# A change to a kernel

A Trainium2 kernel in raw Bass. Each change is traced through the code before it is run; then its result is given, and at the end why.

## The inputs

From the reference program:

~~~python
D_MODEL = 2048
BATCH = 1
SEQ = 256
DEPTH = 2
CHUNK = 64
Q_BLOCK = 128
ROPE_THETA = 10000.0
EPS = 1e-6
NEG_INF = -1e30
N_BRANCH = 4
BRANCH_WIDTH = 512
A_GROUPS = 4
A_GROUP_W = 128
A_WIDTH = A_GROUPS * A_GROUP_W
A_BLOCK = 128
B_HEADS = 4
B_Q_RANK = 512
B_KV_RANK = 256
B_NOPE = 128
B_ROPE = 64
B_V = 128
B_WIDTH = B_HEADS * B_V
C_HEADS = 4
C_HEAD_DIM = 128
C_WIDTH = C_HEADS * C_HEAD_DIM
C_IDX_HEADS = 8
C_IDX_DIM = 64
C_TOPK = 256
D_HEADS = 8
D_KV_HEADS = 2
D_HEAD_DIM = 64
D_WIDTH = D_HEADS * D_HEAD_DIM
D_WINDOW = 128
D_WINDOW_CHUNKS = D_WINDOW // CHUNK
IN_WIDTH = sum(w for _, w in IN_SPLITS)
kernel_name = "chunk_causal_hybrid_gated_parallel_mixers"
_drawn_inputs = setup_inputs
def setup_inputs(seed: int = 0) -> dict:
    key = jax.random.key(seed)
    ks = jax.random.split(key, 16)
    f32 = jnp.float32
    def nrm(k, shape, scale):
        return jax.random.normal(k, shape, f32) * scale
    return {
        "x": nrm(ks[0], (BATCH, SEQ, D_MODEL), 1.0),
        "pre_norm_g": 1.0 + nrm(ks[1], (DEPTH, D_MODEL), 0.02),
        "w_in": nrm(ks[2], (DEPTH, D_MODEL, IN_WIDTH), D_MODEL ** -0.5),
        "a_ln_g": 1.0 + nrm(ks[3], (DEPTH, A_WIDTH), 0.02),
        "a_w_s": nrm(ks[4], (DEPTH, A_GROUPS, A_BLOCK, A_BLOCK), A_BLOCK ** -0.5),
        "a_b_s": 1.0 + nrm(ks[5], (DEPTH, A_GROUPS, A_BLOCK), 0.02),
        "b_q_norm_g": 1.0 + nrm(ks[6], (DEPTH, B_Q_RANK), 0.02),
        "b_kv_norm_g": 1.0 + nrm(ks[7], (DEPTH, B_KV_RANK), 0.02),
        "b_w_uq": nrm(ks[8], (DEPTH, B_Q_RANK, B_HEADS, B_NOPE + B_ROPE), B_Q_RANK ** -0.5),
        "b_w_ukv": nrm(ks[9], (DEPTH, B_KV_RANK, B_HEADS, B_NOPE + B_V), B_KV_RANK ** -0.5),
        "c_ik_norm_g": 1.0 + nrm(ks[10], (DEPTH, C_IDX_DIM), 0.02),
        "d_sinks": nrm(ks[11], (DEPTH, D_HEADS), 0.5),
        "w_branch": nrm(ks[12], (DEPTH, N_BRANCH, BRANCH_WIDTH, D_MODEL), BRANCH_WIDTH ** -0.5),
        "w_out": nrm(ks[13], (DEPTH, D_MODEL, D_MODEL), D_MODEL ** -0.5),
        "post_norm_g": 1.0 + nrm(ks[14], (DEPTH, D_MODEL), 0.02),
    }
def setup_inputs(seed=0):
    import zlib
    import numpy as np
    out = dict(_drawn_inputs(seed))
    spreads = {}
    factors = {'a_ln_g': 3.243, 'a_b_s': 2.791, 'b_q_norm_g': 8.0, 'b_kv_norm_g': 6.114, 'd_sinks': 8.0}
    for name, (base, spread) in spreads.items():
        noise = np.random.default_rng([zlib.crc32(name.encode()), seed]).standard_normal(out[name].shape)
        drawn = base * np.exp(spread * noise) if base else spread * noise
        out[name] = __import__('jax').numpy.asarray(drawn.astype(out[name].dtype))
    for name, factor in factors.items():
        out[name] = (out[name] * factor).astype(out[name].dtype)
    return out
~~~

## The kernel

This version passes the check below. Parts that the changes do not touch are left out, as marked.

~~~python
from contextlib import ExitStack
import numpy as np
import concourse.bass as bass
from concourse import mybir
F32 = mybir.dt.float32
F32R = mybir.dt.float32r
BF16 = mybir.dt.bfloat16
I32 = mybir.dt.int32
ALU = mybir.AluOpType
ACT = mybir.ActivationFunctionType
AX_X = mybir.AxisListType.X
P = 128
DEPTH, SEQ, D_MODEL = 2, 256, 2048
TT = SEQ // P
KT = D_MODEL // P
CHUNK = 64
N_BRANCH, BW = 4, 512
BKT = BW // P
A_GROUPS = 4
B_HEADS, B_NOPE, B_ROPE, B_V = 4, 128, 64, 128
B_Q_RANK, B_KV_RANK = 512, 256
QW = B_NOPE + B_ROPE
KVW = B_NOPE + B_V
C_HEADS, C_DIM = 4, 128
I_HEADS, I_DIM = 8, 64
N_SEL = SEQ // 4
D_HEADS, D_KV, D_DIM = 8, 2, 64
EPS = 1e-6
NEG = -1e30
TAKEN = -3e38
COL = {}
# ... lines 32 to 37 left out
MIX = _at
KC = 2
NW = 512
MG = 12
MW = MIX // MG
SLOTS = 4
CPG = KT // KC
NG = D_MODEL // NW
GATES = N_BRANCH * NG
LATENT_AT = 9
LATENT = 8
CPB = BKT // KC
CG = CPG + CPB
# ... lines 51 to 53 left out
CHUNKS = OUT0 + NG * CPG
assert MW * MG == MIX and CHUNKS % SLOTS == 0 and LATENT0 % SLOTS == 0 and MW % 2 == 0
LAT_GROUPS = 4
DR_GATE = MG + LAT_GROUPS
DR_OUT = DR_GATE + GATES
DRAINS = DR_OUT + NG
PAIRS = 2
GELU_C, GELU_S = 0.044715, float(np.sqrt(2.0 / np.pi))
PE_STEPS = ([f"hT{b}" for b in range(8)] +
# ... lines 63 to 65 left out
ACT_STEPS = (["gains"] + [f"hT{b}" for b in range(8)] +
             ["ss", "gelu", "zA", "B1", "zB", "yA", "B3k", "B3q", "B4", "zC", "B5", "zD", "yB",
              "C1", "C2", "C3", "C4", "C5", "C6", "yC", "D1", "D2", "D4", "D3", "D5", "yD",
              "M0", "M1", "M2"] + [f"sq{n}{t}" for n in range(4) for t in range(2)])
DVE_STEPS = (["hT0", "hT1", "xn1", "hT2", "hT3", "xn2", "hT4", "hT5", "xn3", "hT6", "hT7", "rn",
# ... lines 71 to 74 left out
POOL_STEPS = ["mask", "gelu", "kr", "q", "c", "d"]
class Steps:
    def __init__(self, sem, names):
        self.sem, self.names, self.n = sem, names, 0
    def did(self, name):
        assert self.names[self.n] == name, (self.names[self.n], name)
        self.n += 1
        return self.sem, 1
    def at(self, layer, name):
        return layer * len(self.names) + (self.names.index(name) + 1)
def trunk(nc, x, pre_norm_g, w_in, a_ln_g, a_w_s, a_b_s, b_q_norm_g, b_kv_norm_g, b_w_uq, b_w_ukv,
          c_ik_norm_g, d_sinks, w_branch, w_out, post_norm_g, tables, masks, out):
    with ExitStack() as ctx:
        def sb(name, shape, dt=F32):
            return ctx.enter_context(nc.sbuf_tensor(name, shape, dt))
        def sem(name):
            return ctx.enter_context(nc.semaphore(name))
        wide = sb("wide", [P, TT, D_MODEL])
        area = sb("area", [P, TT, D_MODEL])
        lhs = sb("lhs", [P, 2, KT, SEQ], F32R)
        yT = sb("yT", [P, 2, 2, BKT, SEQ], F32R)
# ... lines 96 to 98 left out
        proj = sb("proj", [P, TT, MIX])
        gate = sb("gate", [P, TT, NW])
        turned = sb("turned", [P, 12 * SEQ])
        tmp = sb("tmp", [P, 2, NW])
        gains = sb("gains", [P, 1352])
        tabs = sb("tabs", [P, 512])
        mask = sb("mask", [P, 3, SEQ], BF16)
        sel = sb("sel", [P, TT, SEQ], BF16)
        gcols = sb("gcols", [P, 40])
        gcol = sb("gcol", [P, KT])
        bcol = sb("bcol", [P, A_GROUPS])
        ms = sb("ms", [P, 4])
        rn = sb("rn", [P, TT])
        rn_half = sb("rn_half", [P, TT])
        rs = sb("rs", [P, 4])
        half = sb("half", [P, 4], I32)
        nt = sb("nt", [P, 4])
        mh = sb("mh", [P, 4])
        ss = sb("ss", [P, TT])
        sq = sb("sq", [P, TT, NG])
        bn = sb("bn", [P, TT, 6])
        mv = sb("mv", [P, TT, 2])
        mx = sb("mx", [P, TT, 8])
        nmx = sb("nmx", [P, TT, 8])
        ex = sb("ex", [P, TT, 8])
        sums = sb("sums", [P, TT, 8])
        rinv = sb("rinv", [P, TT, 8])
        iw = sb("iw", [P, TT, I_HEADS])
        top = sb("top", [P, 8])
        ps = ctx.enter_context(nc.psum_tensor("ps", [P, 8, 512], F32))
        consts_loaded, x_stored, out_stored = sem("consts_loaded"), sem("x_stored"), sem("out_stored")
        head_ready = sem("head_ready")
        masks_loaded = sem("masks_loaded")
        wide_cleared, out_ready = sem("wide_cleared"), sem("out_ready")
        raw_loaded = [sem(f"raw_loaded{s}") for s in range(SLOTS)]
        hi_done, lo_done, mm_done = sem("hi_done"), sem("lo_done"), sem("mm_done")
        act_drained, dve_drained = sem("act_drained"), sem("dve_drained")
        aw_loaded, gains_loaded, post_loaded = sem("aw_loaded"), sem("gains_loaded"), sem("post_loaded")
        res_loaded = [sem(f"res_loaded{n}") for n in range(NG)]
        gcols_turned = sem("gcols_turned")
        dve_link, pool_link = sem("dve_link"), sem("pool_link")
        dve_waited, pool_waited = sem("dve_waited"), sem("pool_waited")
        pe_s, act_s = Steps(sem("pe_steps"), PE_STEPS), Steps(sem("act_steps"), ACT_STEPS)
        dve_s, pool_s = Steps(sem("dve_steps"), DVE_STEPS), Steps(sem("pool_steps"), POOL_STEPS)
# ... lines 143 to 148 left out
        g_ln, g_q, g_kv, g_ik, sink = (gains[:, 0:512], gains[:, 512:1024], gains[:, 1024:1280],
                                       gains[:, 1280:1344], gains[:, 1344:1352])
        def part(name, w, t=slice(None)):
            return proj[:, t, COL[name]:COL[name] + w]
        gelu_arg = wide[:, :, 0:2 * BW]
        lat_q = wide[:, :, 0:B_HEADS * QW]
        lat_kv = wide[:, :, 768:768 + B_HEADS * KVW]
        a_w = wide[:, :, 1792:2048]
        q_rope = wide[:, :, 1792:2048]
        idx_score, idx_work = proj[:, :, 512:768], proj[:, :, 1024:1280]
        ik_twice, kr_twice = proj[:, :, 1280:1408], proj[:, :, 1408:1536]
        dk_twice = proj[:, :, COL["b_ckv"]:COL["b_ckv"] + 256]
        prob, probT = area[:, 0], area[:, 1]
        post_g = proj[:, 0, 0:D_MODEL]
        gain_rows = proj[0:40, 0, 0:P]
        mask_rows = proj[:, 1, 0:3 * SEQ].rearrange("p (i s) -> p i s", i=3)
        def rows(at, n):
            return turned[:, at * SEQ:(at + n) * SEQ].rearrange("p (k s) -> p k s", k=n)
# ... lines 167 to 170 left out
        def bank(b, a=0, n=512):
            return ps[:, b, a:a + n]
        def wslot(buf, slot, n):
            return buf[:, slot, 0:n]
        def w_width(j):
            if LATENT0 <= j < LATENT0 + LATENT // 2:
                return KC * (B_HEADS * QW // 2)
            if LATENT0 + LATENT // 2 <= j < LATENT0 + LATENT:
                return B_HEADS * KVW // 2
            if j < GATE0:
                return KC * MW
            return KC * NW
        def load_residual(eng, src, n):
            c = slice(n * NW, (n + 1) * NW)
            eng.dma_start(area[:, :, c], src[0].rearrange("(t p) d -> p t d", p=P)[:, :, c]).then_inc(res_loaded[n], 16)
        block = ctx.enter_context(nc.Block())
        @block.sync
        def _(sp):
            load_residual(sp, x, 0)
            sp.dma_start(tabs[:], tables).then_inc(consts_loaded, 16)
            sp.dma_start(gain_rows[0:DEPTH * KT], pre_norm_g.rearrange("l (k p) -> (l k) p", p=P)).then_inc(consts_loaded, 16)
            sp.dma_start(gain_rows[DEPTH * KT:40], a_b_s.rearrange("l g p -> (l g) p")).then_inc(consts_loaded, 16)
            def load(l, j, slot, src, n):
                sp.wait_ge(lo_done, l * CHUNKS + j + 1)
                dst = wslot(raw, slot, n)
                k = src.shape[1]
                sp.dma_start(dst.rearrange("p (k n) -> p k n", k=k), src).then_inc(raw_loaded[slot], 16)
            def of(w, l, k0, nk, c0, n):
                return w[bass.ds(l, 1), k0 * P:(k0 + nk) * P, bass.ds(c0, n)].rearrange("a (k p) n -> p (a k) n", p=P)
            with nc.sync.Fori(0, DEPTH, 1) as l:
                def mix_groups(g0, n, j0):
                    with nc.sync.Fori(0, n, 1) as g:
                        for c in range(CPG):
                            load(l, j0 + c + g * CPG, c % SLOTS, of(w_in, l, KC * c, KC, g0 * MW + g * MW, MW), KC * MW)
# ... lines 205 to 221 left out
                with nc.sync.Fori(0, GATES // 2, 1) as g2:
                    for h in range(2):
                        for c in range(CG):
                            j = GATE0 + h * CG + c + g2 * (2 * CG)
                            if c < CPG:
                                src = of(w_in, l, KC * c, KC, g2 * (2 * NW) + (MIX + h * NW), NW)
                            else:
                                k0 = KC * (c - CPG)
                                src = w_branch[bass.ds(l, 1), bass.ds(g2 // 2, 1), k0 * P:(k0 + KC) * P,
                                               bass.ds((g2 % 2) * (2 * NW) + h * NW, NW)].rearrange(
                                    "a b (k p) n -> p (a b k) n", p=P)
                            load(l, j, (GATE0 + h * CG + c) % SLOTS, src, KC * NW)
                sp.wait_ge(dve_s.sem, dve_s.at(l, "yD"))
                sp.wait_ge(x_stored, l * (NG * 16) + NG * 16)
                for n in range(NG):
                    load_residual(sp, out, n)
                with nc.sync.Fori(0, NG, 1) as g:
                    for c in range(CPG):
                        load(l, OUT0 + c + g * CPG, c % SLOTS, of(w_out, l, KC * c, KC, g * NW, NW), KC * NW)
            for n in range(NG):
                c = slice(n * NW, (n + 1) * NW)
                if n == 0:
                    sp.wait_ge(head_ready, 2 * DEPTH + 2)
                else:
                    sp.wait_ge(out_ready, n)
                sp.dma_start(out[0].rearrange("(t p) d -> p t d", p=P)[:, :, c], wide[:, :, c]).then_inc(out_stored, 16)
            sp.wait_ge(out_stored, NG * 16)
        @block.gpsimd
        def _(pool):
            links = [0]
            POOL_LINKS = 30
            def link(ins):
                links[0] += 1
                ins.then_inc(pool_link, 1)
                pool.wait_ge(pool_link, l * POOL_LINKS + links[0])
            def rope(dst, src, cos, sin, t, heads, d, copies=1, step=None):
                def halves(ap):
                    return ap.rearrange("p (h e d) -> p h e d", h=heads, e=2)
                hd = d // 2
                a = tmp[:, 0, 0:heads * d].rearrange("p (h e d) -> p h e d", h=heads, e=2)
                b = tmp[:, 1, 0:heads * d].rearrange("p (h e d) -> p h e d", h=heads, e=2)
                c4 = cos[:, t].unsqueeze(1).unsqueeze(1).to_broadcast([P, heads, 2, hd])
                s3 = sin[:, t].unsqueeze(1).to_broadcast([P, heads, hd])
                pool.tensor_tensor(a, src, c4, ALU.mult)
                pool.tensor_tensor(b[:, :, 0], src[:, :, 1], s3, ALU.mult)
                link(pool.tensor_tensor(b[:, :, 1], src[:, :, 0], s3, ALU.mult))
                for i in range(copies):
                    pool.tensor_tensor(dst[i][:, :, 0], a[:, :, 0], b[:, :, 0], ALU.subtract)
                    last = pool.tensor_tensor(dst[i][:, :, 1], a[:, :, 1], b[:, :, 1], ALU.add)
                return last
            def split_heads(ap, heads):
                return ap.rearrange("p (h e d) -> p h e d", h=heads, e=2)
            pool.memset(tmp[:, 0, 0:8], 0.0).then_inc(lo_done, SLOTS)
            pool.memset(tmp[:, 0, 8:16], 0.0).then_inc(act_drained, PAIRS)
            pool.memset(tmp[:, 0, 16:24], 0.0).then_inc(dve_drained, PAIRS)
            pool.memset(wide[:, 0], 0.0).then_inc(wide_cleared, 1)
            with nc.gpsimd.Fori(0, DEPTH, 1) as l:
                pool.wait_ge(hi_done, l * CHUNKS + 1)
                n = w_width(0)
                pool.tensor_tensor(wslot(w_lo, 0, n), wslot(raw, 0, n), wslot(w_hi, 0, n).bitcast(F32),
                                   ALU.subtract).then_inc(lo_done, 1)
                def store(n):
                    c = slice(n * NW, (n + 1) * NW)
                    if n == 0:
                        pool.wait_ge(head_ready, l * 2 + 2)
                    else:
                        pool.wait_ge(dve_s.sem, dve_s.at(l, f"xn{n}"))
                    pool.sem_inc(pool_waited, 1)
                    pool.dma_start(out[0].rearrange("(t p) d -> p t d", p=P)[:, :, c], wide[:, :, c]).then_inc(x_stored, 16)
                store(0)
                pool.dma_start(mask_rows, masks).then_inc(masks_loaded, 16)
# ... lines 293 to 298 left out
                pool.wait_ge(pe_s.sem, pe_s.at(l, "hT7"))
                pool.wait_ge(act_s.sem, act_s.at(l, "ss"))
                pool.wait_ge(x_stored, l * (NG * 16) + NG * 16)
                for t in range(TT):
                    pool.dma_start(a_w[:, t].rearrange("p (g s) -> p g s", g=2),
# ... lines 304 to 310 left out
                pool.sem_inc(pool_waited, 1)
                link(pool.tensor_scalar(gelu_arg, gelu_arg, GELU_C, 1.0, ALU.mult, ALU.add))
                pool.tensor_tensor(gelu_arg, gelu_arg, uv, ALU.mult).then_inc(*pool_s.did("gelu"))
                pool.wait_ge(dve_s.sem, dve_s.at(l, "A2"))
# ... lines 315 to 358 left out
                pool.wait_ge(dve_s.sem, dve_s.at(l, "yD"))
                pool.dma_start(post_g, post_norm_g[bass.ds(l, 1)].to_broadcast([P, D_MODEL])).then_inc(post_loaded, 16)
            assert links[0] == POOL_LINKS, links[0]
        @block.scalar
        def _(act):
            def split(l, j, jn=None):
                jn = j if jn is None else jn
                n, s = w_width(jn), jn % SLOTS
                act.wait_ge(raw_loaded[s], (l * CHUNKS + (j - s)) * (16 // SLOTS) + 16)
                act.wait_ge(mm_done, l * CHUNKS + j + 1)
                act.activation(wslot(w_hi, s, n), wslot(raw, s, n), ACT.Copy).then_inc(hi_done, 1)
            def splits(l, a, b):
                for j in range(a, b):
                    split(l, j)
            def drain(l, q, dst, seen, scale=1.0):
                act.wait_ge(mm_done, l * CHUNKS + seen + 1 + SLOTS)
                act.activation(dst, bank((q % 2) * 2, 0, dst.shape[-1]), ACT.Copy, scale=scale).then_inc(act_drained, 1)
            def turned_hi(l, name, b, dst, scale=1.0, last=True):
                act.wait_ge(pe_s.sem, pe_s.at(l, name))
                ins = act.activation(dst, bank(b), ACT.Copy, scale=scale)
                if last:
                    ins.then_inc(*act_s.did(name))
            def softmax(t, heads, b0, at, scale):
                width = P * (t + 1)
                per = 512 // width
                for h in range(heads):
                    last = act.activation(prob[:, at + h * width:at + (h + 1) * width],
                                          bank(b0 + h // per, (h % per) * width, width), ACT.Exp,
                                          bias=nmx[:, t, h:h + 1], scale=scale, accum_out=sums[:, t, h:h + 1])
                return last
            def half_tanh(name, part_name):
                act.activation(gate[:], part(part_name, BW), ACT.Tanh, scale=0.5).then_inc(*act_s.did(name))
            def evac(dst, b, a=0, n=512):
                return act.activation(dst, bank(b, a, n), ACT.Copy)
            act.wait_ge(res_loaded[0], 16)
            for n in range(1, NG):
                load_residual(act, x, n)
            act.wait_ge(gcols_turned, 2)
            with nc.scalar.Fori(0, DEPTH, 1) as l:
                def input_hi(b):
                    act.wait_ge(pe_s.sem, pe_s.at(l, f"hT{b}"))
                    for i in range(2):
                        k = 2 * b + i
                        last = act.activation(lhs[:, 0, k], bank(4 + b % 4, i * SEQ, SEQ), ACT.Copy, scale=gcol[:, k:k + 1])
                    last.then_inc(*act_s.did(f"hT{b}"))
                act.activation(gcol[:], gcols[:, bass.ds(l * KT, KT)], ACT.Copy)
                act.activation(bcol[:], gcols[:, bass.ds(l * A_GROUPS + DEPTH * KT, A_GROUPS)], ACT.Copy).then_inc(*act_s.did("gains"))
                splits(l, 0, 1)
                act.wait_ge(act_s.sem, act_s.at(l, "gains"))
                input_hi(0)
                input_hi(1)
                splits(l, 1, 3)
                input_hi(2)
                input_hi(3)
                splits(l, 3, 5)
                input_hi(4)
                input_hi(5)
                splits(l, 5, 7)
                input_hi(6)
                input_hi(7)
                splits(l, 7, 8)
                act.activation(area[:, 0], wide[:, 0], ACT.Square, accum_out=ss[:, 0:1])
                act.activation(area[:, 1], wide[:, 1], ACT.Square, accum_out=ss[:, 1:2]).then_inc(*act_s.did("ss"))
                act.wait_ge(dve_s.sem, dve_s.at(l, "rn"))
                with nc.scalar.Fori(0, 2, 1) as i:
                    for h in range(2):
                        j0 = (1 + h) * CPG
                        for c in range(4):
                            split(l, i * (2 * CPG) + (j0 + c), j0 + c)
                        act.wait_ge(mm_done, (l * CHUNKS + (j0 + SLOTS)) + i * (2 * CPG))
                        act.activation(proj[:, 0, bass.ds(i * (2 * MW) + h * MW, MW)], bank(h * 2, 0, MW), ACT.Copy,
                                       scale=rn[:, 0:1]).then_inc(act_drained, 1)
                        for c in range(4, CPG):
                            split(l, i * (2 * CPG) + (j0 + c), j0 + c)
                rn_of_tile = rn[:, 0:1]
                def col(g):
                    return proj[:, 0, g * MW:(g + 1) * MW]
                j = 5 * CPG
                splits(l, j, j + 4)
                drain(l, 4, col(4), j - 1, rn_of_tile)
                splits(l, j + 4, j + 5)
                act.wait_ge(pool_s.sem, pool_s.at(l, "gelu"))
                act.activation(gelu_arg, gelu_arg, ACT.Tanh, scale=GELU_S).then_inc(*act_s.did("gelu"))
                splits(l, j + 5, j + 8)
                half_tanh("zA", "a_z")
                for g in (6, 7, 8):
                    j = g * CPG
                    splits(l, j, j + 4)
# ... lines 447 to 496 left out
                for G in range(GATES):
# ... lines 498 to 504 left out
                    if G > 0:
                        act.wait_ge(mm_done, l * CHUNKS + (j - 3) + 1 + SLOTS)
                        if G == 1:
                            act.wait_ge(dve_s.sem, dve_s.at(l, "zD"))
                        else:
                            act.wait_ge(dve_drained, l * DRAINS + DR_GATE + G - 1 + PAIRS)
                        for t in range(TT):
# ... lines 512 to 589 left out
                def out_squares(n):
                    act.wait_ge(mm_done, l * CHUNKS + OUT0 + (n + 1) * CPG + SLOTS)
                    b0 = (n % 2) * 2
                    act.activation(gate[:, 0], bank(b0), ACT.Square, accum_out=sq[:, 0, n:n + 1]).then_inc(*act_s.did(f"sq{n}0"))
                    act.wait_ge(dve_s.sem, dve_s.at(l, f"og{n}"))
                    act.activation(gate[:, 1], bank(b0 + 1), ACT.Square, accum_out=sq[:, 1, n:n + 1]).then_inc(*act_s.did(f"sq{n}1"))
                for n in range(1, NG):
                    j = OUT0 + n * CPG
                    splits(l, j, j + 4)
                    out_squares(n - 1)
                    splits(l, j + 4, j + 8)
                act.wait_ge(pe_s.sem, pe_s.at(l, "out3"))
                act.activation(gate[:, 0], bank(2), ACT.Square, accum_out=sq[:, 0, 3:4]).then_inc(*act_s.did("sq30"))
                act.wait_ge(mm_done, (l + 1) * CHUNKS + SLOTS)
                act.activation(gate[:, 1], bank(3), ACT.Square, accum_out=sq[:, 1, 3:4]).then_inc(*act_s.did("sq31"))
                assert act_s.n == len(ACT_STEPS)
        @block.vector
        def _(dve):
            links = [0]
            DVE_LINKS = 133
            def link(ins):
                links[0] += 1
                ins.then_inc(dve_link, 1)
                dve.wait_ge(dve_link, l * DVE_LINKS + links[0])
            def own_wait():
                dve.sem_inc(dve_waited, 1)
            def split(l, j, jn=None):
                jn = j if jn is None else jn
                n, s = w_width(jn), jn % SLOTS
                dve.wait_ge(hi_done, l * CHUNKS + j + 1)
                dve.tensor_tensor(wslot(w_lo, s, n), wslot(raw, s, n), wslot(w_hi, s, n).bitcast(F32),
                                  ALU.subtract).then_inc(lo_done, 1)
            def splits(l, a, b):
                for j in range(a, b):
                    split(l, j)
            def drain(l, q, dst, seen, scale=1.0):
                dve.wait_ge(mm_done, l * CHUNKS + seen + 1 + SLOTS)
                dve.tensor_scalar(dst, bank((q % 2) * 2 + 1, 0, dst.shape[-1]), scale, None, ALU.mult).then_inc(dve_drained, 1)
            def rsqrt(n):
                v, y, a, m = ms[:, 0:n], rs[:, 0:n], nt[:, 0:n], mh[:, 0:n]
                dve.tensor_scalar(m, v, -0.5, None, ALU.mult)
                link(dve.tensor_scalar(half[:, 0:n], v.bitcast(I32), 1, None, ALU.logical_shift_right))
                link(dve.tensor_scalar(y.bitcast(I32), half[:, 0:n], -1.0, float(0x5f3759df), ALU.mult, ALU.add))
                for i in range(3):
                    for c in range(n):
                        yc = y[:, c:c + 1]
                        last = dve.scalar_tensor_tensor(out=a[:, c:c + 1], in0=yc, scalar=yc, in1=m[:, c:c + 1],
                                                        op0=ALU.mult, op1=ALU.mult)
                    link(last)
                    last = dve.scalar_tensor_tensor(out=y, in0=a, scalar=1.5, in1=y, op0=ALU.add, op1=ALU.mult)
                    if i < 2:
                        link(last)
                return last
            def mean_square(dst, v, n):
                return dve.tensor_tensor_reduce(gate[:, 0, 0:n], v, v, 1.0 / n, EPS,
                                                ALU.mult, ALU.add, dst)
            def turned_lo(l, name, b, dst, hi, scale=1.0, last=True):
                ins = dve.scalar_tensor_tensor(out=dst, in0=bank(b), scalar=scale, in1=hi.bitcast(F32),
                                               op0=ALU.mult, op1=ALU.subtract)
                if last:
                    ins.then_inc(*dve_s.did(name))
            def both(buf, i, k):
                return (buf[:, i, k:k + 2].rearrange("p k s -> p (k s)"))
            def y_turned(name, buf, scale):
                dve.wait_ge(act_s.sem, act_s.at(l, name))
                for i in range(2):
                    turned_lo(l, name, 4 + i, both(yT[:, buf], 1, 2 * i), both(yT[:, buf], 0, 2 * i), scale, last=(i == 1))
            def times_silu(name, part_name):
                dve.wait_ge(act_s.sem, act_s.at(l, name))
                z = part(part_name, BW)
                dve.scalar_tensor_tensor(out=z, in0=gate[:], scalar=1.0, in1=z, op0=ALU.add, op1=ALU.mult).then_inc(*dve_s.did(name))
            def zero_others(tiles):
                for r in range(2):
                    dve.memset(tiles[(1 - r) * 64:(2 - r) * 64, r], 0.0)
            def row_max(l, t, heads, width, b0):
                per = 512 // width
                for b in range(heads // per):
                    last = dve.tensor_reduce(mx[:, t, b * per:(b + 1) * per],
                                             bank(b0 + b).rearrange("p (h s) -> p h s", h=per), AX_X, ALU.max)
                return last
            def attended(name, dst, z, b0, heads, ts):
                dve.wait_ge(pe_s.sem, pe_s.at(l, name))
                for i, t in enumerate(ts):
                    r = rinv[:, t, 0:heads].unsqueeze(2).to_broadcast([P, heads, BW // heads])
                    link(dve.tensor_tensor(dst[:, t].rearrange("p (h d) -> p h d", h=heads),
                                           bank(b0 + i).rearrange("p (h d) -> p h d", h=heads), r, ALU.mult))
                    last = dve.tensor_tensor(dst[:, t], dst[:, t], z[:, t], ALU.mult)
                last.then_inc(*dve_s.did(name))
            rn_of_tile = rn[:, 1:2]
            def col(g):
                return proj[:, 1, g * MW:(g + 1) * MW]
            def residual(n, part=0, parts=1):
                w = NW // parts
                c = slice(n * NW + part * w, n * NW + (part + 1) * w)
                for t in range(TT):
                    last = dve.scalar_tensor_tensor(out=wide[:, t, c], in0=wide[:, t, c], scalar=rs[:, t:t + 1], in1=area[:, t, c],
                                                    op0=ALU.mult, op1=ALU.add)
                return last
            dve.memset(top[:], 0.0).then_inc(mm_done, SLOTS)
            dve.memset(rs[:], 0.0)
            dve.memset(wide[:, 1], 0.0).then_inc(wide_cleared, 1)
            dve.wait_ge(gcols_turned, 1)
            dve.tensor_copy(gcols[:], bank(0, 0, 40)).then_inc(gcols_turned, 1)
            dve.wait_ge(wide_cleared, 2)
            def stream_head(count):
                dve.wait_ge(res_loaded[0], count)
                for i in range(2):
                    residual(0, i, 2).then_inc(head_ready, 1)
            stream_head(16)
            with nc.vector.Fori(0, DEPTH, 1) as l:
                def stream(n):
                    dve.wait_ge(res_loaded[n], l * 16 + 16)
                    residual(n).then_inc(*dve_s.did(f"xn{n}"))
                def input_lo(b):
                    dve.wait_ge(act_s.sem, act_s.at(l, f"hT{b}"))
                    for i in range(2):
                        k = 2 * b + i
                        last = dve.scalar_tensor_tensor(out=lhs[:, 1, k], in0=bank(4 + b % 4, i * SEQ, SEQ), scalar=gcol[:, k:k + 1],
                                                        in1=lhs[:, 0, k].bitcast(F32), op0=ALU.mult, op1=ALU.subtract)
                    last.then_inc(*dve_s.did(f"hT{b}"))
                input_lo(0)
                input_lo(1)
                stream(1)
                dve.wait_ge(lo_done, l * CHUNKS + 1 + SLOTS)
                splits(l, 1, 3)
                input_lo(2)
                input_lo(3)
                stream(2)
                splits(l, 3, 5)
                input_lo(4)
                input_lo(5)
                dve.wait_ge(dve_drained, l * DRAINS + PAIRS)
                stream(3)
                splits(l, 5, 7)
                input_lo(6)
                input_lo(7)
                splits(l, 7, 8)
                dve.wait_ge(pool_s.sem, pool_s.at(l, "mask"))
                dve.wait_ge(act_s.sem, act_s.at(l, "ss"))
                link(dve.tensor_scalar(ms[:, 0:TT], ss[:], 1.0 / D_MODEL, EPS, ALU.mult, ALU.add))
                link(rsqrt(TT))
                dve.tensor_scalar(rn_half[:], rs[:, 0:TT], 0.5, None, ALU.mult)
                dve.tensor_copy(rn[:], rs[:, 0:TT]).then_inc(*dve_s.did("rn"))
                with nc.vector.Fori(0, 2, 1) as i:
                    for h in range(2):
                        j0 = (1 + h) * CPG
                        for c in range(4):
                            split(l, i * (2 * CPG) + (j0 + c), j0 + c)
                        dve.wait_ge(mm_done, (l * CHUNKS + (j0 + SLOTS)) + i * (2 * CPG))
                        dve.tensor_scalar(proj[:, 1, bass.ds(i * (2 * MW) + h * MW, MW)], bank(h * 2 + 1, 0, MW), rn[:, 1:2], None,
                                          ALU.mult).then_inc(dve_drained, 1)
                        for c in range(4, CPG):
                            split(l, i * (2 * CPG) + (j0 + c), j0 + c)
                j = 5 * CPG
                splits(l, j, j + 4)
                drain(l, 4, col(4), j - 1, rn_of_tile)
                splits(l, j + 4, j + 5)
                dve.wait_ge(pe_s.sem, pe_s.at(l, "A1"))
                wt = bank(4).rearrange("p (g s) -> p g s", g=A_GROUPS)
                dve.tensor_copy(a_wT[0:64], wt[0:64])
                dve.memset(a_wT[64:128, :, 0:64], 0.0)
                dve.tensor_copy(a_wT[64:128, :, 64:128], wt[64:128, :, 64:128]).then_inc(*dve_s.did("A1"))
                splits(l, j + 5, j + 8)
                j = 6 * CPG
                splits(l, j, j + 1)
                dve.wait_ge(act_s.sem, act_s.at(l, "gelu"))
                u, v = part("a_u", BW), part("a_v", BW)
                dve.scalar_tensor_tensor(out=u, in0=gelu_arg[:, :, 0:BW], scalar=1.0, in1=u, op0=ALU.add, op1=ALU.mult)
                link(dve.scalar_tensor_tensor(out=v, in0=gelu_arg[:, :, BW:2 * BW], scalar=1.0, in1=v, op0=ALU.add, op1=ALU.mult))
                for t in range(TT):
                    last = dve.bn_stats(bn[:, t], v[:, t])
# ... lines 761 to 768 left out
                link(last)
                link(dve.tensor_scalar(ms[:, 0:2], mv[:, :, 1], 0.25, EPS, ALU.mult, ALU.add))
                link(rsqrt(2))
                link(dve.tensor_scalar(rs[:, 0:2], rs[:, 0:2], 0.5, None, ALU.mult))
                for t in range(TT):
                    last = dve.tensor_scalar(v[:, t], v[:, t], mv[:, t, 0:1], rs[:, t:t + 1], ALU.subtract, ALU.mult)
# ... lines 775 to 784 left out
                for t in range(TT):
                    link(mean_square(ms[:, t:t + 1], cq[:, t], B_Q_RANK))
                    link(mean_square(ms[:, 2 + t:3 + t], ckv[:, t], B_KV_RANK))
                link(rsqrt(4))
                for t in range(TT):
# ... lines 790 to 797 left out
                for t in range(TT):
                    link(dve.tensor_tensor(v[:, t].rearrange("p (g s) -> p g s", g=A_GROUPS),
                                           bank(4 + t).rearrange("p (g s) -> p g s", g=A_GROUPS), bb, ALU.add))
                link(dve.tensor_tensor(u, u, v, ALU.mult))
                dve.tensor_tensor(u, u, part("a_z", BW), ALU.mult).then_inc(*dve_s.did("A2"))
# ... lines 803 to 860 left out
                def maxima(name, out_name, b0s, heads, ts, scale):
                    dve.wait_ge(pe_s.sem, pe_s.at(l, name))
                    for t in ts:
                        last = row_max(l, t, heads, 128 * (t + 1), b0s[t])
                    link(last)
                    a, b = ts[0], ts[-1] + 1
                    dve.tensor_scalar(nmx[:, a:b, 0:heads], mx[:, a:b, 0:heads], -scale, None, ALU.mult).then_inc(*dve_s.did(out_name))
                maxima("B4", "B4max", (4, 5), B_HEADS, (0, 1), QW ** -0.5)
                splits(l, j + 5, j + 8)
                def sink_maxima(name, out_name, t):
                    dve.wait_ge(pe_s.sem, pe_s.at(l, name))
                    link(row_max(l, t, D_HEADS, 128 * (t + 1), 4))
                    link(dve.scalar_tensor_tensor(out=mx[:, t], in0=mx[:, t], scalar=D_DIM ** -0.5, in1=sink, op0=ALU.mult, op1=ALU.max))
                    dve.tensor_tensor(ex[:, t], sink, mx[:, t], ALU.subtract)
                    dve.tensor_scalar(nmx[:, t], mx[:, t], -1.0, None, ALU.mult).then_inc(*dve_s.did(out_name))
                def index_score(name, t):
                    width = 128 * (t + 1)
                    dve.wait_ge(act_s.sem, act_s.at(l, name))
                    for h in range(I_HEADS):
                        prev = mask[:, 1, SEQ - width:SEQ] if h == 0 else idx_score[:, t, 0:width]
                        last = dve.scalar_tensor_tensor(out=idx_score[:, t, 0:width], in0=probT[:, h * width:(h + 1) * width],
                                                        scalar=iw[:, t, h:h + 1], in1=prev, op0=ALU.mult, op1=ALU.add)
                        if h < I_HEADS - 1:
                            link(last)
                    last.then_inc(*dve_s.did(name))
                    dve.wait_ge(dve_s.sem, dve_s.at(l, name))
                def select(name, t, r0, r1):
                    width = 128 * (t + 1)
                    first, dst = idx_score[:, t, 0:width], idx_work[:, t, 0:width]
                    for r in range(r0, r1):
                        src = dst if r else first
                        own_wait()
                        link(dve.max(top[:], src))
                        own_wait()
                        link(dve.match_replace(dst, top[:], src, TAKEN))
                    if r1 == N_SEL // 8:
                        link(dve.tensor_scalar(dst, dst, TAKEN, None, ALU.not_equal))
                        dve.tensor_scalar(sel[:, t, 0:width], dst, NEG, None, ALU.mult).then_inc(*dve_s.did(name))
                def merge(G, ahead=lambda: None):
                    b, n = G // NG, G % NG
                    dve.wait_ge(act_drained, l * DR_OUT + DR_GATE + G + 1 + PAIRS)
# ... lines 902 to 911 left out
                for G in range(GATES):
# ... lines 913 to 952 left out
                    if G == 7:
                        dve.wait_ge(act_s.sem, act_s.at(l, "D2"))
                        link(dve.tensor_tensor(sums[:, 0], sums[:, 0], ex[:, 0], ALU.add))
                        dve.reciprocal(rinv[:, 0], sums[:, 0])
                        dve.wait_ge(pe_s.sem, pe_s.at(l, "D4"))
# ... lines 958 to 987 left out
                    if G == 8:
                        dve.wait_ge(act_s.sem, act_s.at(l, "D3"))
                        link(dve.tensor_tensor(sums[:, 1], sums[:, 1], ex[:, 1], ALU.add))
                        dve.reciprocal(rinv[:, 1], sums[:, 1])
                        dve.wait_ge(pe_s.sem, pe_s.at(l, "D5"))
# ... lines 993 to 1011 left out
                def out_drain(n):
                    dve.wait_ge(mm_done, l * CHUNKS + OUT0 + (n + 1) * CPG + SLOTS)
                    dve.wait_ge(post_loaded, l * 16 + 16)
                    c, b0 = slice(n * NW, (n + 1) * NW), (n % 2) * 2
                    dve.tensor_tensor(wide[:, 1, c], bank(b0 + 1), post_g[:, c], ALU.mult).then_inc(*dve_s.did(f"og{n}"))
                    dve.wait_ge(act_s.sem, act_s.at(l, f"sq{n}0"))
                    dve.tensor_tensor(wide[:, 0, c], bank(b0), post_g[:, c], ALU.mult).then_inc(dve_drained, 1)
                for n in range(1, NG):
                    j = OUT0 + n * CPG
                    splits(l, j, j + 4)
                    out_drain(n - 1)
                    splits(l, j + 4, j + 8)
                def last_group(t):
                    return dve.tensor_tensor(wide[:, t, 3 * NW:], bank(2 + t), post_g[:, 3 * NW:], ALU.mult)
                dve.wait_ge(act_s.sem, act_s.at(l, "sq30"))
                last_group(0)
                dve.wait_ge(act_s.sem, act_s.at(l, "sq31"))
                link(dve.tensor_reduce(ms[:, 0:2], sq[:], AX_X, ALU.add))
                link(dve.tensor_scalar(ms[:, 0:2], ms[:, 0:2], 1.0 / D_MODEL, EPS, ALU.mult, ALU.add))
                link(rsqrt(TT))
                stream_head(l * 16 + 32)
                last_group(1).then_inc(dve_drained, 1)
                assert dve_s.n == len(DVE_STEPS)
            assert links[0] == DVE_LINKS, links[0]
            for n in range(1, NG):
                if n == NG - 1:
                    dve.wait_ge(dve_drained, DEPTH * DRAINS + PAIRS)
                dve.wait_ge(res_loaded[n], DEPTH * 16 + 16)
                residual(n).then_inc(out_ready, 1)
        @block.tensor
        def _(pe):
            def chunk(l, j, jn, left, k0, nk, n, b0, first, last):
                s = jn % SLOTS
                pe.wait_ge(lo_done, l * CHUNKS + j + 1 + SLOTS)
                wh = wslot(w_hi, s, nk * n).rearrange("p (k n) -> p k n", k=nk)
                wl = wslot(w_lo, s, nk * n).rearrange("p (k n) -> p k n", k=nk)
                for k in range(nk):
                    for t in range(TT):
                        hi, lo = (left[:, i, k0 + k, t * P:(t + 1) * P] for i in range(2))
                        o = bank(b0 + t, 0, n)
                        a, z = first and k == 0, last and k == nk - 1
                        pe.matmul(o, hi, wh[:, k], start=a, stop=False)
                        pe.matmul(o, hi, wl[:, k], start=False, stop=False)
                        mm = pe.matmul(o, lo, wh[:, k], start=False, stop=z)
                mm.then_inc(mm_done, 1)
            def chunks(l, j0, left, n, b0, a, b, total=CPG):
                for c in range(a, b):
                    chunk(l, j0 + c, j0 + c, left, KC * c, KC, n, b0, c == 0, c == total - 1)
            def pair_free(l, q):
                pe.wait_ge(act_drained, l * DR_OUT + q + 1 + PAIRS)
                pe.wait_ge(dve_drained, l * DRAINS + q + 1 + PAIRS)
            def turn(b, col, src):
                n = src.shape[-1]
                return pe.transpose(ps[0:n, b, col:col + P], src, ident)
            def turn_y(name, src, b0=4):
                for k in range(BKT):
                    for t in range(TT):
                        last = turn(b0 + k // 2, (k % 2) * SEQ + t * P, src[:, t, k * P:(k + 1) * P])
                last.then_inc(*pe_s.did(name))
            def turn_heads(b0, src, n):
                for k in range(n):
                    for t in range(TT):
                        last = turn(b0 + k // 2, (k % 2) * SEQ + t * P, src[:, t, k * P:(k + 1) * P])
                return last
            def seen(step, name):
                pe.wait_ge(step.sem, step.at(l, name))
            def scores(t, heads, b0, m, qk):
                width = 128 * (t + 1)
                per = 512 // width
                for h in range(heads):
                    b = b0 + h // per
                    if h % per == 0:
                        pe.matmul(bank(b), identb, m.unsqueeze(1).to_broadcast([P, per, width]), start=True, stop=True)
                    pairs = qk(h, width)
                    for i, (q, k) in enumerate(pairs):
                        mm = pe.matmul(bank(b, (h % per) * width, width), q, k, start=False,
                                       stop=True, skip_group_check=True)
                return mm
            def turn_prob(t, heads, b0, at):
                width = 128 * (t + 1)
                i = 0
                for h in range(heads):
                    for k in range(t + 1):
                        last = turn(b0 + i // 4, (i % 4) * P, prob[:, at + h * width + k * P:at + h * width + (k + 1) * P])
                        i += 1
                return last
            def weigh(t, heads, b, at, d, value):
                for h in range(heads):
                    for k in range(t + 1):
                        i = h * (t + 1) + k
                        mm = pe.matmul(bank(b, h * d, d), probT[:, at + i * P:at + (i + 1) * P], value(k, h),
                                       start=(k == 0), stop=(k == t))
                return mm
            def keep_clock(n):
                for i in range(n):
                    pe.matmul(bank(7), ident, tabs[:], start=True, stop=True)
            pe.wait_ge(consts_loaded, 48)
            pe.transpose(ps[:, 0, 0:40], gain_rows, tabs[0:40, 0:40]).then_inc(gcols_turned, 1)
            pe.wait_ge(gcols_turned, 2)
            with nc.tensor.Fori(0, DEPTH, 1) as l:
                for c in range(CPG):
                    if c in (0, 1, 3, 5):
                        n = (c + 1) // 2
                        for b in (2 * n, 2 * n + 1):
                            if n == 0:
                                pe.wait_ge(head_ready, l * 2 + b + 1)
                            else:
                                seen(dve_s, f"xn{n}")
                            if b >= 4:
                                seen(dve_s, f"hT{b - 4}")
                            for i in range(2):
                                for t in range(TT):
                                    k = 2 * b + i
                                    last = turn(4 + b % 4, i * SEQ + t * P, wide[:, t, k * P:(k + 1) * P])
                            last.then_inc(*pe_s.did(f"hT{b}"))
                        if n == 0:
# ... lines 1128 to 1130 left out
                with nc.tensor.Fori(0, 2, 1) as i:
                    for h in range(2):
                        if h == 1:
                            pe.wait_ge(act_drained, i * 2 + (l * DR_OUT + 1 + PAIRS))
                            pe.wait_ge(dve_drained, i * 2 + (l * DRAINS + 1 + PAIRS))
                        else:
                            pe.wait_ge(act_drained, i * 2 + (l * DR_OUT + PAIRS))
                            pe.wait_ge(dve_drained, i * 2 + (l * DRAINS + PAIRS))
# ... lines 1139 to 1200 left out
                        def qk(t):
                            def of_head(h, width):
                                return [(qnT[:, h, t * P:(t + 1) * P], knT[:, h, 0:width]),
                                        (qrT[:, h // 2, t * P:(t + 1) * P], krT[:, h % 2, 0:width])]
                            return of_head
# ... lines 1206 to 1223 left out
                for G in range(GATES):
# ... lines 1225 to 1239 left out
                        def index(t):
                            width = 128 * (t + 1)
                            per = 512 // width
                            for h in range(I_HEADS):
                                mm = pe.matmul(bank(4 + h // per, (h % per) * width, width), ciqT[:, h // 2, t * P:(t + 1) * P],
                                               cikT[:, h % 2, 0:width], start=True, stop=True)
                            return mm
# ... lines 1247 to 1249 left out
                        def qk(t):
                            return lambda h, width: [(cqT[:, h, t * P:(t + 1) * P], ckT[:, 0, 0:width])]
# ... lines 1252 to 1269 left out
                        def qk(t):
                            def of_head(h, width):
                                return [(dqT[:, h // 2, t * P:(t + 1) * P],
                                         dkT[:, 2 * (h // (D_HEADS // D_KV)) + h % 2, 0:width])]
                            return of_head
# ... lines 1275 to 1309 left out
                        def qk(t):
                            def of_head(h, width):
                                return [(dqT[:, h // 2, t * P:(t + 1) * P],
                                         dkT[:, 2 * (h // (D_HEADS // D_KV)) + h % 2, 0:width])]
                            return of_head
# ... lines 1315 to 1327 left out
                    if G == GATES - 1:
                        turn_heads(4, wide, 8).then_inc(*pe_s.did("M0"))
                    b = G // NG
                    if G % NG == 0:
# ... lines 1332 to 1337 left out
                seen(dve_s, "M0")
                turn_heads(4, wide[:, :, 2 * NW:3 * NW], 4).then_inc(*pe_s.did("M1"))
                for n in range(NG):
                    if n == 0:
# ... lines 1342 to 1349 left out
                    if n == 0:
                        chunks(l, j, lhs, NW, b0, 0, 3)
                        pe.wait_ge(dve_drained, l * DRAINS + DR_OUT + PAIRS)
                        turn_heads(6, wide[:, :, 3 * NW:4 * NW], 4).then_inc(*pe_s.did("M2"))
                        chunks(l, j, lhs, NW, b0, 3, 4)
                        seen(dve_s, "M1")
# ... lines 1356 to 1360 left out
                    else:
# ... lines 1362 to 1365 left out
                        for t in range(TT):
                            for k in range(KC):
# ... lines 1368 to 1370 left out
                                mm = pe.matmul(bank(b0 + t), lo, wh[:, k], start=False, stop=k == KC - 1)
                            mm.then_inc(*(pe_s.did("out3") if t == 0 else (mm_done, 1)))
                keep_clock(4)
                assert pe_s.n == len(PE_STEPS)
# ... lines 1375 to 1379 left out
    for dim, at in ((64, 128), (128, 256)):
# ... lines 1381 to 1391 left out
_INS = ["x", "pre_norm_g", "w_in", "a_ln_g", "a_w_s", "a_b_s", "b_q_norm_g", "b_kv_norm_g", "b_w_uq", "b_w_ukv",
        "c_ik_norm_g", "d_sinks", "w_branch", "w_out", "post_norm_g"]
def kernel(**inputs):
# ... lines 1395 to 1399 left out
    for name, a in [(n, np.ascontiguousarray(inputs[n])) for n in _INS] + [("tables", tab), ("masks", masks)]:
        arrays[f"in_{name}_dram"] = a
        args.append(nc.dram_tensor(f"in_{name}_dram", a.shape, mybir.dt.from_np(a.dtype), kind="ExternalInput").ap())
    args.append(nc.dram_tensor("out_0_dram", (1, SEQ, D_MODEL), F32, kind="ExternalOutput").ap())
# ... lines 1404 to 1407 left out
~~~

## The check

Each version is built for the chip and then run in the instruction-level simulator with its race detector on. The run must end, and the outputs must be finite and agree with the reference within bounds. A version can fail by a data race, a semaphore race, a deadlock, NaN or inf, wrong values, a read of memory that it has not written, or a refusal by the build. The simulator fills memory that was never written with NaN and refuses most reads of bytes that still belong to an earlier tile.

## Change 1, to the kernel above

~~~diff
--- before.py
+++ after.py
@@ -114,7 +114,7 @@
         half = sb("half", [P, 4], I32)
         nt = sb("nt", [P, 4])
         mh = sb("mh", [P, 4])
-        ss = sb("ss", [P, TT])
+        ss = sb("ss", [P, TT, 2])
         sq = sb("sq", [P, TT, NG])
         bn = sb("bn", [P, TT, 6])
         mv = sb("mv", [P, TT, 2])
@@ -238,14 +238,16 @@
                 with nc.sync.Fori(0, NG, 1) as g:
                     for c in range(CPG):
                         load(l, OUT0 + c + g * CPG, c % SLOTS, of(w_out, l, KC * c, KC, g * NW, NW), KC * NW)
-            for n in range(NG):
-                c = slice(n * NW, (n + 1) * NW)
-                if n == 0:
-                    sp.wait_ge(head_ready, 2 * DEPTH + 2)
-                else:
-                    sp.wait_ge(out_ready, n)
+            for i in range(2):
+                c = slice(i * NW // 2, (i + 1) * NW // 2)
+                sp.wait_ge(head_ready, 2 * DEPTH + i + 1)
                 sp.dma_start(out[0].rearrange("(t p) d -> p t d", p=P)[:, :, c], wide[:, :, c]).then_inc(out_stored, 16)
-            sp.wait_ge(out_stored, NG * 16)
+            for n in range(1, NG):
+                for t in range(TT):
+                    c = slice(n * NW, (n + 1) * NW)
+                    sp.wait_ge(out_ready, (n - 1) * TT + t + 1)
+                    sp.dma_start(out[0, t * P:(t + 1) * P, c], wide[:, t, c]).then_inc(out_stored, 16)
+            sp.wait_ge(out_stored, (2 + (NG - 1) * TT) * 16)
         @block.gpsimd
         def _(pool):
             links = [0]
@@ -414,17 +416,22 @@
                 input_hi(4)
                 input_hi(5)
                 splits(l, 5, 7)
+                def squares(part, c, step):
+                    act.wait_ge(dve_s.sem, dve_s.at(l, step))
+                    for t in range(TT):
+                        last = act.activation(area[:, t, c], wide[:, t, c], ACT.Square, accum_out=ss[:, t, part:part + 1])
+                    return last
+                squares(0, slice(0, 3 * NW), "xn2")
                 input_hi(6)
                 input_hi(7)
                 splits(l, 7, 8)
-                act.activation(area[:, 0], wide[:, 0], ACT.Square, accum_out=ss[:, 0:1])
-                act.activation(area[:, 1], wide[:, 1], ACT.Square, accum_out=ss[:, 1:2]).then_inc(*act_s.did("ss"))
-                act.wait_ge(dve_s.sem, dve_s.at(l, "rn"))
+                squares(1, slice(3 * NW, D_MODEL), "xn3").then_inc(*act_s.did("ss"))
                 with nc.scalar.Fori(0, 2, 1) as i:
                     for h in range(2):
                         j0 = (1 + h) * CPG
                         for c in range(4):
                             split(l, i * (2 * CPG) + (j0 + c), j0 + c)
+                        act.wait_ge(dve_s.sem, dve_s.at(l, "rn"))
                         act.wait_ge(mm_done, (l * CHUNKS + (j0 + SLOTS)) + i * (2 * CPG))
                         act.activation(proj[:, 0, bass.ds(i * (2 * MW) + h * MW, MW)], bank(h * 2, 0, MW), ACT.Copy,
                                        scale=rn[:, 0:1]).then_inc(act_drained, 1)
@@ -606,7 +613,7 @@
         @block.vector
         def _(dve):
             links = [0]
-            DVE_LINKS = 133
+            DVE_LINKS = 134
             def link(ins):
                 links[0] += 1
                 ins.then_inc(dve_link, 1)
@@ -678,12 +685,14 @@
             rn_of_tile = rn[:, 1:2]
             def col(g):
                 return proj[:, 1, g * MW:(g + 1) * MW]
-            def residual(n, part=0, parts=1):
+            def residual(n, part=0, parts=1, each=None):
                 w = NW // parts
                 c = slice(n * NW + part * w, n * NW + (part + 1) * w)
                 for t in range(TT):
                     last = dve.scalar_tensor_tensor(out=wide[:, t, c], in0=wide[:, t, c], scalar=rs[:, t:t + 1], in1=area[:, t, c],
                                                     op0=ALU.mult, op1=ALU.add)
+                    if each is not None:
+                        last.then_inc(each, 1)
                 return last
             dve.memset(top[:], 0.0).then_inc(mm_done, SLOTS)
             dve.memset(rs[:], 0.0)
@@ -726,7 +735,8 @@
                 splits(l, 7, 8)
                 dve.wait_ge(pool_s.sem, pool_s.at(l, "mask"))
                 dve.wait_ge(act_s.sem, act_s.at(l, "ss"))
-                link(dve.tensor_scalar(ms[:, 0:TT], ss[:], 1.0 / D_MODEL, EPS, ALU.mult, ALU.add))
+                link(dve.tensor_reduce(ms[:, 0:TT], ss[:], AX_X, ALU.add))
+                link(dve.tensor_scalar(ms[:, 0:TT], ms[:, 0:TT], 1.0 / D_MODEL, EPS, ALU.mult, ALU.add))
                 link(rsqrt(TT))
                 dve.tensor_scalar(rn_half[:], rs[:, 0:TT], 0.5, None, ALU.mult)
                 dve.tensor_copy(rn[:], rs[:, 0:TT]).then_inc(*dve_s.did("rn"))
@@ -735,6 +745,7 @@
                         j0 = (1 + h) * CPG
                         for c in range(4):
                             split(l, i * (2 * CPG) + (j0 + c), j0 + c)
+                        dve.wait_ge(dve_s.sem, dve_s.at(l, "rn"))
                         dve.wait_ge(mm_done, (l * CHUNKS + (j0 + SLOTS)) + i * (2 * CPG))
                         dve.tensor_scalar(proj[:, 1, bass.ds(i * (2 * MW) + h * MW, MW)], bank(h * 2 + 1, 0, MW), rn[:, 1:2], None,
                                           ALU.mult).then_inc(dve_drained, 1)
@@ -1037,7 +1048,7 @@
                 if n == NG - 1:
                     dve.wait_ge(dve_drained, DEPTH * DRAINS + PAIRS)
                 dve.wait_ge(res_loaded[n], DEPTH * 16 + 16)
-                residual(n).then_inc(out_ready, 1)
+                residual(n, each=out_ready)
         @block.tensor
         def _(pe):
             def chunk(l, j, jn, left, k0, nk, n, b0, first, last):
~~~

### Trace

1. The hunks, in order.
- `ss` grows from `[P, TT]` to `[P, TT, 2]`, which is 8 more bytes per partition.
- The SP tail splits the column-group 0 store into two 256-column halves gated by `head_ready`. Groups 1 to 3 become one store per `t`, gated by `out_ready`. The final `out_stored` count changes.
- The two whole-row ACT squares become `squares(0, 0:1536, "xn2")` before `input_hi(6)` and `squares(1, 1536:2048, "xn3")` after chunk 7. The ACT wait on `rn` moves into the drain loop.
- `DVE_LINKS` goes from 133 to 134.
- `residual` gains `each`.
- The DVE statistics gain a linked `tensor_reduce` over `ss`.
- The DVE drain loop gains a wait on its own `rn` step.
- The final residuals use `each=out_ready`.

2. `ss` cells. The writes are `accum_out=ss[:, t, part:part + 1]` for t = 0, 1 and part = 0, 1: four `[P, 1]` cells, all written in each layer. The only reader is `dve.tensor_reduce(ms[:, 0:TT], ss[:], AX_X, ALU.add)`, from `[P, 2, 2]` to `[P, 2]`. This is the form already used for `sq[:]`, where `[P, 2, 4]` goes to `ms[:, 0:2]`. The reader waits for ACT `ss`, which is incremented by the t = 1, part = 1 square. The other three squares precede it on ACT, whose queue the Trainium skill calls strict FIFO. No cell is read unwritten, and the two partial sums add up to the sum over 2048 columns.

3. First SP half. `stream_head` increments `head_ready` twice before the loop and twice per layer, so the total is 6 for DEPTH 2. The new waits are `2 * DEPTH + i + 1` = 5, then 6. Increment 5 follows the t = 1 write of `residual(0, 0, 2)`, that is, columns 0:256 for both t. The slice `i * NW // 2` gives 0:256 and 256:512. Increment 6 belongs to the second half. Only DVE increments this semaphore, in its program order. The store of 0:256 may overlap DVE writing 256:512, but those bytes are disjoint.

4. Could the early half overwrite `out` in DRAM while group 0 is still being loaded from it? The layer-1 `stream_head(48)` waits for `res_loaded[0]` at 48, the full count of all three loads of that group, before either half is computed. Pool's earlier writes to `out` are covered by SP's wait on `x_stored` before `load_residual(sp, out, n)`. Both orders hold.

5. Remaining SP stores. `residual(n, each=out_ready)` increments once per t:
- n = 1 gives 1 and 2; n = 2 gives 3 and 4; n = 3 gives 5 and 6.
- The waits `(n - 1) * TT + t + 1` are 1, 2, 3, 4, 5, 6.

Each increment sits on the very instruction that writes `wide[:, t, c]`, and the DMA reads exactly that `[128, 512]`. Before n = 3, DVE waits for `dve_drained` to reach its final count, so `last_group(1)` has landed. `last_group(0)` precedes several completed links. The final count is (2 + 3·2)·16 = 128, from eight DMAs of 16. It is waited for only at its total, so no partial count can stand for another DMA.

6. Does `squares(0)` read `wide` too early? Columns 0:512 come from `stream_head`, 512:1024 from `xn1` and 1024:1536 from `xn2`. All are DVE writes in that order, and `xn2` is attached to the last, t = 1. PE already relies on the same step to read both t rows. The wait `dve_s.at(l, "xn2")` covers the range. `squares(1)` needs 1536:2048 and waits for `xn3`.

7. Does the scratch output overwrite residual input? `squares(0)` writes `area[:, t, 0:1536]`. Its DVE readers are residuals 0, 1 and 2, all complete by `xn2`. Residual 3 may run at the same moment, but it reads `area` 1536:2048 and writes `wide` 1536:2048, disjoint from both sides of `squares(0)`. The last quarter of `area` is overwritten only after `xn3`. The loads into `area` were waited for by DVE before those residuals. Pool's stores read `wide`, not `area`.

8. Can the new wait on `xn2` deadlock? At that point ACT has finished `hT0` to `hT5` and chunks 0 to 6. DVE reaches `stream(2)` after `input_lo(3)` and chunks 1 and 2, which need from ACT only `hT3` and `hi_done` for those chunks. `res_loaded[2]` comes from a DMA already issued. `xn3` needs `hT5`, the chunks up to 4 and the previous layer's drains. Neither depends on ACT past the wait, so there is no cycle.

9. Later overwrites of `wide`: Pool's DMA into `a_w`, columns 1792:2048, still waits for ACT `ss`, now attached to the last square. ACT order puts `squares(0)` before it, so that guard covers both parts. Lines 304 to 310 are left out; the printed guard precedes them.

10. The moved ACT wait. Chunks 8 to 11 may now split before `rn`. `split` touches only `w_hi` and `raw`, under `raw_loaded[s]` and `mm_done`. For j = 11, `mm_done` of 12 less the initial 4 means chunk 7 is consumed, and DVE computes that chunk's low part before `rn`. The drain that reads `rn[:, 0:1]` and writes `proj[:, 0]` still has the wait in front of it, in all four trips. That wait also still keeps the write behind the old `post_g` readers, since DVE's `last_group(1)` precedes `rn`.

11. What did the removed early wait supply indirectly? Formerly `hi_done` for chunk 8 implied that `rn` was complete, which let DVE read its own `rn[:, 1:2]` as a pointer scalar. The Trainium skill warns that a Vector read-after-write with no semaphore can read a stale per-partition scalar. The new line `dve.wait_ge(dve_s.sem, dve_s.at(l, "rn"))` restores that order. The increment sits earlier in the same stream, so the wait cannot block itself. `rn_half` is written just before the `rn` copy and is covered with it.

12. Links. One `link` is added per layer, inside the loop: 133 + 1 = 134, matching the constant. `tensor_reduce` to the in-place `tensor_scalar` on `ms`, and that to `rsqrt`, are each linked.

13. Legality. The squares are SBUF to SBUF on ACT with up to 1536 elements. The reduce is along the free dimension, which Vector supports. In `squares` the parameter `part` shadows the helper `part`, but the body never calls the helper. The 8-byte growth of `ss` is small, and a total cannot be formed because lines 96 to 98 are left out.

14. Weighing. No fault came out of the traced steps. The riskiest new access is `squares(0)` writing `area` while DVE still streams group 3; it closes on the `xn2` wait and the disjoint 0:1536 and 1536:2048 ranges. Second is DVE's read of `rn` without ACT's indirect order, closed by the added own wait. The forecast is a pass.

Verdict before the run: it passes the check (chance of passing: 89 in 100).

### Result

The version passed the check.

## Why change 1 passed

A near version failed with a data race:

~~~text
RaceCondition: Single-core race (core 0)
READ(rn) without proper synchronization with prior op WRITE(rn) which is DVE instruction #53, but this READ is only synchronized with DVE instructions through #51.
Prior Instruction I-3465 : DVE TensorCopy out=[dt.float32@rn_set:[[2, 128], [1, 2]]] in=[dt.float32@rs_set:[[4, 128], [1, 2]]]  update:S[dve_steps]++1
[cut]
~~~

From that version to this one:

~~~diff
--- before.py
+++ after.py
@@ -746,4 +746,5 @@
                         for c in range(4):
                             split(l, i * (2 * CPG) + (j0 + c), j0 + c)
+                        dve.wait_ge(dve_s.sem, dve_s.at(l, "rn"))
                         dve.wait_ge(mm_done, (l * CHUNKS + (j0 + SLOTS)) + i * (2 * CPG))
                         dve.tensor_scalar(proj[:, 1, bass.ds(i * (2 * MW) + h * MW, MW)], bank(h * 2 + 1, 0, MW), rn[:, 1:2], None,
~~~

The change could most easily have broken at DVE's read of `rn[:, 1:2]` in the drain loop. DVE writes it with `dve.tensor_copy(rn[:], rs[:, 0:TT]).then_inc(*dve_s.did("rn"))`, which is not linked. In the kernel before the change, ACT waited for `rn` ahead of its splits in that loop. DVE's own `split` waits for `hi_done` of those chunks, so DVE reached its drain only after ACT had seen `rn`. Change 1 moves ACT's wait behind the four splits, and that indirect order goes.

The added `dve.wait_ge(dve_s.sem, dve_s.at(l, "rn"))` puts it back directly. The near version lacks only this line. Its message names `READ(rn)` against the `TensorCopy` into `rn_set` that updates `dve_steps`, synchronized only through DVE instruction #51 while the write is #53. The printed part of the message does not name the reader. The one added line stands in the drain loop just before the `tensor_scalar` with scalar `rn[:, 1:2]`, and with it the race is gone, which points to that read.

The rule comes from the message and from the Trainium skill's Vector page: program order on the engine does not make a read-after-write safe, and a `[P,1]` scalar operand can be read stale. There, one intervening DVE op also removes the staleness. Four split subtractions stand between write and read here, so harm on a chip is unclear (not run).

The trace in hindsight. The forecast was right. Step 11 decided it: it found the order that ACT's early wait had supplied through `hi_done`, and closed it with the new DVE wait; the near version's message confirms that risk. Recounts agree: `head_ready` waits of 5 and 6, `out_ready` 1 to 6, `out_stored` (2 + 6)·16 = 128, links 133 + 1 = 134, and `mm_done` of 12 less 4 for chunk 7. Step 9 rests partly on left-out lines and says so; step 13 leaves the space total open, and the passing build settles that. The pass also settles the doubts about `area` and `xn2` for the simulator only.

To carry over. When a wait on one engine is moved later, check which other engines got their order through it, including an engine's read of its own earlier result, and find the wait that now supplies that order.
